# RG-LRU block, differential attention and two gated convolutional feed-forward layers

A Trainium2 kernel in Tile, and a series of changes to it. Each change is traced through the code, then its result is given.

The kernel walks one list of weight units; in iteration `i` it issues `load` for a unit ahead, `cutw` for a nearer one, the deferred stages that `S.run_due(i)` finds due, and then the unit's matmuls into a `pacc` tile. Outside the sums of squares and the transposes, each float32 operand of TensorE is split into a high and a low float32r part, and three matmuls per block of at most 128 rows form the product. ScalarE makes the high parts and the activations, VectorE the low parts, the evacuations of `pacc` and the scans, GpSimd the state copies and some products, and the SP queue the weight loads. Stages hang on a unit through `S.chain` or `S.at` with a lag in units, and `S.force` runs pending stages early when a key is missing. Under `tc.manual_schedule()` each engine receives its instructions in code order; tile dependencies and slot releases supply the waits between engines.

## The inputs

The reference program's inputs, by name, type and shape:

~~~text
x_prompt: float32 [1, 256, 2048]
x_sample: float32 [1, 32, 2048]
state_rglru_conv: float32 [1, 1, 3, 2048]
state_rglru_h: float32 [1, 1, 2048]
cache_attn_k: float32 [1, 1, 256, 16, 128]
cache_attn_v: float32 [1, 1, 256, 8, 256]
state_ffn_conv: float32 [2, 1, 2, 11264]
rg_norm: float32 [1, 2048]
rg_w_in: float32 [1, 2048, 4096]
rg_conv_w: float32 [1, 4, 2048]
rg_conv_b: float32 [1, 2048]
rg_gate_w: float32 [1, 16, 128, 256]
rg_gate_b: float32 [1, 16, 256]
rg_log_lambda: float32 [1, 2048]
rg_w_out: float32 [1, 2048, 2048]
at_norm: float32 [1, 2048]
at_w_qkv: float32 [1, 2048, 6144]
at_lambda: float32 [1, 4, 128]
at_subln: float32 [1, 256]
at_w_out: float32 [1, 2048, 2048]
ffn_norm: float32 [2, 2048]
ffn_w_up: float32 [2, 2048, 11264]
ffn_conv_w: float32 [2, 3, 11264]
ffn_conv_b: float32 [2, 11264]
ffn_w_down: float32 [2, 5632, 2048]
final_norm: float32 [2048]
~~~

## The kernel

This version passes the check below.

~~~python
import math
from contextlib import ExitStack
import numpy as np
import concourse.bacc as bacc
import concourse.bass as bass
import concourse.tile as tile
from concourse import bass_utils, mybir
from concourse.masks import make_identity
F32 = mybir.dt.float32
F32R = mybir.dt.float32r
I32 = mybir.dt.int32
AF = mybir.ActivationFunctionType
OP = mybir.AluOpType
AX = mybir.AxisListType
P = 128
D = 2048
NS, NP = 32, 256
T = NS + NP
KC = D // P
DFF = 5632
NF = DFF // P
HALF = NF // 2
NH = 8
EPS = 1e-6
NEG = -1e30
LAM0 = 0.8 - 0.6 * math.exp(-0.3 * 1)
SCALE = 128.0 ** -0.5
REC_W = 296
REC_N = 292
REC_P = 36
UP_W = 292
UP_N = 290
UP_P = 34
RG_COLS = {}
FF_COLS = {}
def _cols(table, parts):
    off = 0
    for name, n in parts:
        table[name] = (off, n)
        off += n
    return off
N_RG = _cols(RG_COLS, [("norm", KC), ("cw", 4 * KC), ("cb", KC), ("gb", 2 * KC), ("ll", KC),
                       ("h0", KC), ("hist", 3 * KC), ("an", KC), ("sub", 2), ("fin", KC)])
N_FF = _cols(FF_COLS, [("n0", KC), ("n1", KC)]
             + [(f"{k}{l}", n * 2 * NF) for l in range(2) for k, n in (("w", 3), ("b", 1), ("h", 2))])
class Stream:
    def __init__(self):
        self.units = []
        self.pending = []
        self.done = set()
        self.seq = 0
    def at(self, due, fn):
        self.pending.append((due, self.seq, fn))
        self.seq += 1
    def chain(self, base, *stages):
        if stages:
            lag, fn = stages[0]
            def run():
                fn()
                self.chain(base, *stages[1:])
            self.at(base + lag, run)
    def run_due(self, now):
        while True:
            ready = [e for e in self.pending if e[0] <= now]
            if not ready:
                return
            e = min(ready, key=lambda a: (a[0], a[1]))
            self.pending.remove(e)
            e[2]()
    def force(self, keys):
        while any(k not in self.done for k in keys):
            e = min(self.pending, key=lambda a: (a[0], a[1]))
            self.pending.remove(e)
            e[2]()
def trunk(ctx, tc, d, prefetch=3, ahead=2):
    nc = tc.nc
    S = Stream()
    const = ctx.enter_context(tc.tile_pool(name="const", bufs=1))
    main = ctx.enter_context(tc.tile_pool(name="main", bufs=1))
    wpool = ctx.enter_context(tc.tile_pool(name="wpool", bufs=3))
    com = ctx.enter_context(tc.tile_pool(name="com", bufs=2))
    pacc = ctx.enter_context(tc.tile_pool(name="pacc", bufs=4, space=bass.MemoryType.PSUM))
    psS = ctx.enter_context(tc.tile_pool(name="psS", bufs=1, space=bass.MemoryType.PSUM))
    psA = ctx.enter_context(tc.tile_pool(name="psA", bufs=2, space=bass.MemoryType.PSUM))
    x = [main.tile([P, T], F32, tag=f"x{c}", name=f"x{c}") for c in range(KC)]
    xh = [main.tile([P, T], F32R, tag=f"xh{c}", name=f"xh{c}") for c in range(KC)]
    xl = [main.tile([P, T], F32R, tag=f"xl{c}", name=f"xl{c}") for c in range(KC)]
    Hh = [main.tile([P, T], F32R, tag=f"Hh{c}", name=f"Hh{c}") for c in range(KC)]
    Hl = [main.tile([P, T], F32R, tag=f"Hl{c}", name=f"Hl{c}") for c in range(KC)]
    crg = const.tile([P, N_RG], F32, tag="crg", name="crg")
    cff = const.tile([P, N_FF], F32, tag="cff", name="cff")
    ones = const.tile([P, P], F32, tag="ones", name="ones")
    ident = const.tile([P, P], F32, tag="ident", name="ident")
    lamb = const.tile([P, 4, P], F32, tag="lamb", name="lamb")
    lam = const.tile([P, 4], F32, tag="lam", name="lam")
    spc = const.tile([P, 6, KC], F32, tag="spc", name="spc")
    subc = const.tile([P, 2], F32, tag="subc", name="subc")
    st_conv = const.tile([P, KC, 2, 3], F32, tag="st_conv", name="st_conv")
    st_h = const.tile([P, KC, 2], F32, tag="st_h", name="st_h")
    st_ff = const.tile([P, 2 * NF, 2, 2], F32, tag="st_ff", name="st_ff")
    recbuf = [const.tile([P, REC_W], F32, tag=f"rec{i}", name=f"rec{i}") for i in range(2)]
    upbuf = [const.tile([P, UP_W], F32, tag=f"up{i}", name=f"up{i}") for i in range(3)]
    def rg(name, i, n=1):
        o = RG_COLS[name][0] + i
        return crg[:, o:o + n]
    def ff(name, i, n=1):
        o = FF_COLS[name][0] + i
        return cff[:, o:o + n]
    def r32(t):
        return t.bitcast(F32)
    def split(hi, lo, src):
        nc.scalar.activation(hi, src, AF.Copy)
        nc.vector.tensor_sub(lo, src, r32(hi))
    def norm_hi(c, gcol):
        nc.scalar.activation(xh[c], x[c], AF.Copy, scale=gcol)
    def norm_lo(c, gcol, key):
        nc.vector.scalar_tensor_tensor(xl[c], x[c], gcol, r32(xh[c]), op0=OP.mult, op1=OP.subtract)
        S.done.add((key, c))
    acc_box = {}
    def norm_sq(c):
        sq = com.tile([P, T], F32, tag="sq", name="sq")
        nc.scalar.activation(sq, x[c], AF.Square)
        if c == 0:
            acc_box["a"] = com.tile([P, T], F32, tag="ssq", name="ssq", bufs=1)
            nc.gpsimd.tensor_copy(acc_box["a"], sq)
        else:
            nc.gpsimd.tensor_add(acc_box["a"], acc_box["a"], sq)
    def rsqrt_row(total, n, tag, bufs):
        v = com.tile([P, T], F32, tag="nv", name="nv", bufs=1)
        z = com.tile([P, T], F32, tag="nz", name="nz", bufs=1)
        y = com.tile([P, T], F32, tag=tag, name=tag, bufs=bufs)
        nc.vector.tensor_scalar(v, total, 1.0 / n, EPS, op0=OP.mult, op1=OP.add)
        nc.vector.tensor_scalar(y.bitcast(I32), v.bitcast(I32), -0.5, float(0x5F3759DF),
                                op0=OP.mult, op1=OP.add)
        for _ in range(3):
            nc.vector.tensor_mul(z, y, y)
            nc.vector.scalar_tensor_tensor(z, z, -0.5, v, op0=OP.mult, op1=OP.mult)
            nc.vector.scalar_tensor_tensor(y, z, 1.5, y, op0=OP.add, op1=OP.mult)
        return y
    rb_box = {}
    def norm_row(key):
        ps = psA.tile([P, 512], F32, tag="A", name="ssq_ps")
        nc.tensor.matmul(ps[:, :T], ones, acc_box["a"], start=True, stop=True)
        rb_box["r"] = rsqrt_row(ps[:, :T], D, "rb", 1)
        S.done.add((key, "r"))
    def evac_scaled(dst, ps, key):
        S.force([(key, "r")])
        nc.vector.tensor_mul(dst, ps, rb_box["r"][:, :ps.shape[-1]])
    def tile_units(src, m, k0, cuts, hi, lo, need, done):
        st = {"ps": None}
        out = []
        n = sum(cuts)
        a = 0
        for w in cuts:
            ks = list(range(a, a + w))
            out.append(dict(src=src[m, :, (k0 + a) * P:(k0 + a + w) * P], ks=ks, hi=hi, lo=lo, st=st,
                            first=a == 0, last=a + w == n, need=[need(k) for k in ks], done=done,
                            pre=None))
            a += w
        return out
    def phase(tiles, group):
        out = []
        head, rest = tiles[:group], tiles[group:]
        for i in range(max(len(t) for t in head)):
            for t in head:
                if i < len(t):
                    out.append(t[i])
        for t in rest:
            out += t
        S.units += out
        return out
    def residual_done(m, gcol, key, final):
        def done(i, ps):
            def s1():
                nc.vector.tensor_add(x[m], x[m], ps[:, :T])
                if final is None:
                    return
                if final:
                    norm_sq(m)
                    nc.scalar.activation(x[m], x[m], AF.Copy, scale=gcol)
                    S.done.add((key, m))
                    return
                norm_hi(m, gcol)
                norm_sq(m)
                S.at(i + 2, lambda: norm_lo(m, gcol, key))
            S.at(i + 1, s1)
            if final is not None and m == KC - 1:
                S.at(i + 3, lambda: norm_row(key))
        return done
    rgp_cm = tc.tile_pool(name="rgp", bufs=2)
    rgp = rgp_cm.__enter__()
    pools = {"rg": (rgp_cm, rgp)}
    rgs = {}
    gws = {}
    def gate_weights_load(g):
        raw = rgp.tile([P, 512], F32, tag="gwr", name="gwr", bufs=1)
        nc.sync.dma_start(raw, d["w_gate"][g])
        gws[g] = [raw]
    def gate_weights_split(g):
        hi = rgp.tile([P, 512], F32R, tag="gwh", name="gwh")
        lo = rgp.tile([P, 512], F32R, tag="gwl", name="gwl")
        split(hi, lo, gws[g][0])
        gws[g] = [hi, lo]
    def rec_done(n):
        def done(i, ps):
            buf = recbuf[n % 2]
            e = rgs[n] = {}
            g, k = n // 2, n % 2
            def s1():
                nc.gpsimd.tensor_copy(buf[:, 0:3], rg("hist", 3 * n, 3))
                S.force([("n0", "r")])
                rb = rb_box["r"]
                nc.vector.tensor_mul(buf[:, 3:35], ps[:, 0:NS], rb[:, 0:NS])
                nc.vector.tensor_mul(buf[:, 39:295], ps[:, NS:T], rb[:, NS:T])
                e["xc"] = rgp.tile([P, REC_N], F32, tag="xc", name="xc", bufs=3)
                nc.scalar.activation(e["xc"], buf[:, 0:REC_N], AF.Identity,
                                     scale=rg("cw", n), bias=rg("cb", n))
                nc.gpsimd.tensor_copy(st_conv[:, n, 0, :], buf[:, 292:295])
                nc.gpsimd.tensor_copy(st_conv[:, n, 1, :], buf[:, 32:35])
            def s2():
                for t in range(1, 4):
                    nc.vector.scalar_tensor_tensor(e["xc"], buf[:, t:t + REC_N], rg("cw", t * KC + n),
                                                   e["xc"], op0=OP.mult, op1=OP.add)
                e["h"] = rgp.tile([P, REC_N], F32R, tag="xch", name="xch")
                nc.scalar.activation(e["h"], e["xc"], AF.Copy)
                if k == 0:
                    gate_weights_split(g)
            def s3():
                e["l"] = rgp.tile([P, REC_N], F32R, tag="xcl", name="xcl")
                nc.vector.tensor_sub(e["l"], e["xc"], r32(e["h"]))
            def s4():
                gp = psS.tile([P, 2, 512], F32, tag="S", name="gate_ps")
                wh, wl = gws[g]
                for j in range(2):
                    c0 = (2 * k + j) * P
                    o = gp[:, j, :REC_N]
                    nc.tensor.matmul(o, wh[:, c0:c0 + P], e["h"], start=True, stop=False)
                    nc.tensor.matmul(o, wh[:, c0:c0 + P], e["l"], start=False, stop=False)
                    nc.tensor.matmul(o, wl[:, c0:c0 + P], e["h"], start=False, stop=True)
                r = rgp.tile([P, REC_N], F32, tag="r", name="r", bufs=2)
                e["i"] = rgp.tile([P, REC_N], F32, tag="ip", name="ip", bufs=4)
                nc.scalar.activation(r, gp[:, 0, :REC_N], AF.Sigmoid, bias=rg("gb", 2 * n))
                nc.scalar.activation(e["i"], gp[:, 1, :REC_N], AF.Sigmoid, bias=rg("gb", 2 * n + 1))
                e["t"] = rgp.tile([P, REC_N], F32, tag="t", name="t", bufs=4)
                nc.scalar.activation(e["t"], r, AF.Tanh, scale=spc[:, 0, n:n + 1])
                nc.gpsimd.tensor_mul(e["i"], e["i"], e["xc"])
            def s5():
                e["q"] = rgp.tile([P, REC_N], F32, tag="q", name="q", bufs=2)
                e["a"] = rgp.tile([P, REC_N], F32, tag="a", name="a", bufs=4)
                nc.vector.tensor_scalar(e["q"], e["t"], 1.0, None, op0=OP.add)
                nc.vector.reciprocal(e["q"], e["q"])
                nc.vector.tensor_scalar(e["a"], e["q"], 2.0, -1.0, op0=OP.mult, op1=OP.add)
                nc.gpsimd.tensor_mul(e["i"], e["i"], e["q"])
            stages = [(1, s1), (2, s2), (3, s3), (4, s4), (5, s5)]
            if k == 1:
                def s6():
                    for q in (n - 1, n):
                        u = rgs[q]
                        nc.scalar.activation(u["t"], u["t"], AF.Sqrt, scale=4.0)
                        nc.gpsimd.tensor_mul(u["i"], u["i"], u["t"])
                def s7(q):
                    def f():
                        u = rgs[q]
                        u["hs"] = rgp.tile([P, T], F32, tag="hs", name="hs", bufs=3)
                        nc.vector.tensor_tensor_scan(u["hs"][:, 0:NS], u["a"][:, 0:NS], u["i"][:, 0:NS],
                                                     rg("h0", q), op0=OP.mult, op1=OP.add)
                        nc.vector.tensor_tensor_scan(u["hs"][:, NS:T], u["a"][:, REC_P:REC_N],
                                                     u["i"][:, REC_P:REC_N], 0.0,
                                                     op0=OP.mult, op1=OP.add)
                        nc.gpsimd.tensor_copy(st_h[:, q, :], u["hs"][:, NS - 1:T:NP])
                        S.done.add(("hs", q))
                    return f
                stages += [(6, s6), (7, s7(n - 1)), (7, s7(n))]
            S.chain(i, *stages)
        return done
    def gate_done(n):
        def done(i, ps):
            e = {}
            k = n % 2
            def s1():
                e["y"] = rgp.tile([P, T], F32, tag="y", name="y", bufs=3)
                evac_scaled(e["y"], ps[:, :T], "n0")
            def s2():
                nc.scalar.activation(e["y"], e["y"], AF.Gelu_apprx_tanh)
            def s3():
                S.force([("hs", n)])
                nc.gpsimd.tensor_mul(e["y"], e["y"], rgs[n]["hs"])
            def s4():
                nc.scalar.activation(Hh[n], e["y"], AF.Copy)
            def s5():
                nc.vector.tensor_sub(Hl[n], e["y"], r32(Hh[n]))
                S.done.add(("H0", n))
            w = 0 if k else 2
            S.chain(i, (1, s1), (2 + w, s2), (3 + w, s3), (4 + w, s4), (4 + w, s5))
        return done
    ffx = {}
    def up_done(l, half, j, branch, pair):
        def done(i, ps):
            f = branch * NF + half * HALF + j
            key = f"n{2 * l + 1}"
            def s1():
                buf = pair.setdefault(("buf", branch), upbuf[ffx["n"] % 3])
                ffx["n"] += 1
                nc.gpsimd.tensor_copy(buf[:, 0:2], ff(f"h{l}", 2 * f, 2))
                S.force([(key, "r")])
                rb = rb_box["r"]
                nc.vector.tensor_mul(buf[:, 2:34], ps[:, 0:NS], rb[:, 0:NS])
                nc.vector.tensor_mul(buf[:, 36:292], ps[:, NS:T], rb[:, NS:T])
                c = pair[branch] = ffx["pool"].tile([P, UP_N], F32, tag=f"c{branch}", name="c")
                nc.scalar.activation(c, buf[:, 0:UP_N], AF.Identity,
                                     scale=ff(f"w{l}", f), bias=ff(f"b{l}", f))
                nc.gpsimd.tensor_copy(st_ff[:, f, 0, :], buf[:, 290:292])
                nc.gpsimd.tensor_copy(st_ff[:, f, 1, :], buf[:, 32:34])
            def s2():
                c, buf = pair[branch], pair[("buf", branch)]
                for t in range(1, 3):
                    nc.vector.scalar_tensor_tensor(c, buf[:, t:t + UP_N], ff(f"w{l}", t * 2 * NF + f), c,
                                                   op0=OP.mult, op1=OP.add)
            def s3():
                nc.scalar.activation(pair[0], pair[0], AF.Gelu_apprx_tanh)
            def s3b():
                h = pair["h"] = ffx["pool"].tile([P, T], F32, tag="h", name="h")
                g, u = pair[0], pair[1]
                nc.vector.tensor_mul(h[:, 0:NS], g[:, 0:NS], u[:, 0:NS])
                nc.vector.tensor_mul(h[:, NS:T], g[:, UP_P:UP_N], u[:, UP_P:UP_N])
                nc.scalar.activation(ffx["h"][j], h, AF.Copy)
            def s4():
                nc.vector.tensor_sub(ffx["l"][j], pair["h"], r32(ffx["h"][j]))
                S.done.add((("up", l, half), j))
            if branch == 0:
                S.chain(i, (1, s1), (2, s2), (3, s3))
            else:
                S.chain(i, (1, s1), (2, s2), (3, s3b), (4, s4))
        return done
    at = {}
    def head_cache_load(h):
        p = at["pool"]
        kr = p.tile([P, 2, NP], F32, tag="kr", name="kr", bufs=1)
        vr = p.tile([P, 2, NP], F32, tag="vr", name="vr", bufs=1)
        nc.sync.dma_start(kr, d["cache_k"][h])
        nc.sync.dma_start(vr, d["cache_v"][h])
        at[("cr", h)] = (kr, vr)
    def head_cache_split(h):
        p = at["pool"]
        kr, vr = at[("cr", h)]
        for nm, src in (("k", kr), ("v", vr)):
            hi = p.tile([P, 2, NP], F32R, tag=f"c{nm}h", name="ch", bufs=1)
            lo = p.tile([P, 2, NP], F32R, tag=f"c{nm}l", name="cl", bufs=1)
            split(hi, lo, src)
            at[("c" + nm, h)] = (hi, lo)
    def qk_done(h, which, j):
        def done(i, ps):
            e = {}
            def s1():
                if which == "q" and j == 0:
                    head_cache_load(h)
                p = at["pool"]
                e["f"] = p.tile([P, T], F32, tag="qkf", name="qkf", bufs=3)
                evac_scaled(e["f"], ps[:, :T], "n2")
                e["h"] = p.tile([P, T], F32R, tag=f"{which}h{j}", name="qkh", bufs=1)
                nc.scalar.activation(e["h"], e["f"], AF.Copy)
            def s2():
                p = at["pool"]
                e["l"] = p.tile([P, T], F32R, tag=f"{which}l{j}", name="qkl", bufs=1)
                nc.vector.tensor_sub(e["l"], e["f"], r32(e["h"]))
                at[(which, h, j)] = (e["h"], e["l"])
                if which == "k" and j == 0:
                    head_cache_split(h)
            S.chain(i, (1, s1), (2, s2))
            if which == "k":
                S.at(i + 3, lambda: nc.sync.dma_start(d["o_k"][2 * h + j], e["f"]))
                if j == 1:
                    S.chain(i, (4, lambda: scores(h)), (5, lambda: softmax(h)), (6, lambda: combine(h)),
                            (8, lambda: probs_t(h)), (9, lambda: probs_lo(h)))
        return done
    def mm3(o, a, b, start=True, stop=True):
        (ah, al), (bh, bl) = a, b
        nc.tensor.matmul(o, ah, bh, start=start, stop=False)
        nc.tensor.matmul(o, ah, bl, start=False, stop=False)
        nc.tensor.matmul(o, al, bh, start=False, stop=stop)
    def cut(pair, *sl):
        return tuple(t[sl] for t in pair)
    def scores(h):
        al = slice(None)
        sp = psS.tile([P, 2, 512], F32, tag="S", name="sc_ps")
        at[("sp", h)] = sp
        at[("ss", h)] = []
        for j in range(2):
            q, k = at[("q", h, j)], at[("k", h, j)]
            mm3(sp[:, j, 0:128], cut(q, al, slice(32, 160)), cut(k, al, slice(32, 160)))
            mm3(sp[:, j, 128:384], cut(q, al, slice(160, 288)), cut(k, al, slice(32, 288)))
            ss = psA.tile([P, 512], F32, tag="A", name="ss_ps")
            ck = cut(at[("ck", h)], al, j)
            mm3(ss[:, 0:256], cut(q, al, slice(0, 128)), ck)
            mm3(ss[:, 256:288], cut(q, al, slice(0, 128)), cut(k, al, slice(0, 32)))
            at[("ss", h)].append(ss)
        nc.vector.memset(sp[0:64, :, 64:128], NEG)
        nc.vector.memset(sp[0:64, :, 320:384], NEG)
    def softmax(h):
        p = at["pool"]
        sp, ss = at[("sp", h)], at[("ss", h)]
        mx = p.tile([P, 6], F32, tag="mx", name="mx")
        sm = p.tile([P, 6], F32, tag="sm", name="sm")
        mxs = p.tile([P, 2], F32, tag="mxs", name="mxs")
        sms = p.tile([P, 2], F32, tag="sms", name="sms")
        nc.vector.tensor_reduce(mx[:, 0:2], sp[:, :, 0:128], axis=AX.X, op=OP.max)
        nc.vector.tensor_reduce(mx[:, 2:4], sp[:, :, 128:384], axis=AX.X, op=OP.max)
        nc.vector.tensor_scalar(mx[:, 0:4], mx[:, 0:4], -SCALE, None, op0=OP.mult)
        for j in range(2):
            nc.vector.tensor_reduce(mxs[0:NS, j:j + 1], ss[j][0:NS, 0:T], axis=AX.X, op=OP.max)
        nc.vector.tensor_scalar(mxs[0:NS], mxs[0:NS], -SCALE, None, op0=OP.mult)
        pp = p.tile([P, 2, 384], F32, tag="pp", name="pp", bufs=1)
        pps = p.tile([P, 2, T], F32, tag="pps", name="pps", bufs=1)
        for b, (lo, hi) in enumerate(((0, 128), (128, 384))):
            for j in range(2):
                c = 2 * b + j
                nc.scalar.activation(pp[:, j, lo:hi], sp[:, j, lo:hi], AF.Exp, scale=SCALE,
                                     bias=mx[:, c:c + 1], accum_out=sm[:, c:c + 1])
        for j in range(2):
            nc.scalar.activation(pps[0:NS, j, :], ss[j][0:NS, 0:T], AF.Exp, scale=SCALE,
                                 bias=mxs[0:NS, j:j + 1], accum_out=sms[0:NS, j:j + 1])
        at[("p", h)] = (pp, pps, sm, sms)
    def combine(h):
        pp, pps, sm, sms = at[("p", h)]
        nc.vector.reciprocal(sm[:, 0:4], sm[:, 0:4])
        nc.vector.reciprocal(sms[0:NS], sms[0:NS])
        for c in (1, 3):
            nc.vector.tensor_scalar(sm[:, c:c + 1], sm[:, c:c + 1], lam[:, 3:4], None, op0=OP.mult)
        nc.vector.tensor_scalar(sms[0:NS, 1:2], sms[0:NS, 1:2], lam[0:NS, 3:4], None, op0=OP.mult)
        for b, (lo, hi) in enumerate(((0, 128), (128, 384))):
            nc.vector.tensor_scalar(pp[:, 0, lo:hi], pp[:, 0, lo:hi], sm[:, 2 * b:2 * b + 1], None,
                                    op0=OP.mult)
            nc.vector.scalar_tensor_tensor(pp[:, 0, lo:hi], pp[:, 1, lo:hi], sm[:, 2 * b + 1:2 * b + 2],
                                           pp[:, 0, lo:hi], op0=OP.mult, op1=OP.add)
        nc.vector.tensor_scalar(pps[0:NS, 0, :], pps[0:NS, 0, :], sms[0:NS, 0:1], None, op0=OP.mult)
        nc.vector.scalar_tensor_tensor(pps[0:NS, 0, :], pps[0:NS, 1, :], sms[0:NS, 1:2],
                                       pps[0:NS, 0, :], op0=OP.mult, op1=OP.add)
    def probs_t(h):
        p = at["pool"]
        pp, pps = at[("p", h)][:2]
        tp = psA.tile([P, 512], F32, tag="A", name="pt_ps")
        for b in range(2):
            nc.tensor.transpose(tp[:, 32 * b:32 * b + 32], pps[0:NS, 0, 128 * b:128 * b + 128],
                                ident[0:NS, 0:NS])
        for b in range(3):
            nc.tensor.transpose(tp[:, 64 + 128 * b:192 + 128 * b], pp[:, 0, 128 * b:128 * b + 128], ident)
        nc.tensor.transpose(tp[0:NS, 448:480], pps[0:NS, 0, 256:288], ident[0:NS, 0:NS])
        hi = p.tile([P, 480], F32R, tag="pth", name="pth", bufs=1)
        lo = p.tile([P, 480], F32R, tag="ptl", name="ptl", bufs=1)
        nc.scalar.activation(hi[:, 0:448], tp[:, 0:448], AF.Copy)
        nc.scalar.activation(hi[0:NS, 448:480], tp[0:NS, 448:480], AF.Copy)
        at[("pt", h)] = (hi, lo, tp)
    def probs_lo(h):
        hi, lo, tp = at[("pt", h)]
        nc.vector.tensor_sub(lo[:, 0:448], tp[:, 0:448], r32(hi)[:, 0:448])
        nc.vector.tensor_sub(lo[0:NS, 448:480], tp[0:NS, 448:480], r32(hi)[0:NS, 448:480])
        S.done.add(("pt", h))
    def v_done(h, e_):
        def done(i, ps):
            def s1():
                f = at["pool"].tile([P, T], F32, tag="vf", name="vf")
                evac_scaled(f, ps[:, :T], "n2")
                at[("vf", h, e_)] = f
            def s2():
                f = at[("vf", h, e_)]
                if e_ == 0:
                    for nm, w in (("v0", P), ("v1", P), ("vs", NS)):
                        for z in "hl":
                            at[(nm, h, z)] = at["pool"].tile([P, 256], F32R, tag=nm + z, name=nm + z, bufs=1)
                tp = psA.tile([P, 512], F32, tag="A", name="vt_ps")
                nc.tensor.transpose(tp[:, 0:128], f[:, 32:160], ident)
                nc.tensor.transpose(tp[:, 128:256], f[:, 160:288], ident)
                nc.tensor.transpose(tp[0:NS, 256:384], f[:, 0:32], ident)
                c = slice(128 * e_, 128 * e_ + 128)
                for nm, w, o in (("v0", P, 0), ("v1", P, 128), ("vs", NS, 256)):
                    hi, lo = at[(nm, h, "h")], at[(nm, h, "l")]
                    nc.scalar.activation(hi[0:w, c], tp[0:w, o:o + 128], AF.Copy)
                    nc.vector.tensor_sub(lo[0:w, c], tp[0:w, o:o + 128], r32(hi)[0:w, c])
            S.chain(i, (1, s1), (4 - e_, s2))
            S.at(i + 3, lambda: nc.sync.dma_start(d["o_v"][2 * h + e_], at[("vf", h, e_)]))
            if e_ == 1:
                S.chain(i, (7, lambda: av(h)), (9, lambda: subln(h)))
        return done
    def av(h):
        S.force([("pt", h)])
        p = at["pool"]
        pt = at[("pt", h)][:2]
        cv = at[("cv", h)]
        al = slice(None)
        at[("o", h)] = []
        sqs = []
        for e_ in range(2):
            c = slice(128 * e_, 128 * e_ + 128)
            o = psA.tile([P, 512], F32, tag="A", name="o_ps")
            v0 = tuple(at[("v0", h, z)][:, c] for z in "hl")
            v1 = tuple(at[("v1", h, z)][:, c] for z in "hl")
            vs = tuple(at[("vs", h, z)][0:NS, c] for z in "hl")
            mm3(o[:, 0:32], cut(cv, al, 0, c), cut(pt, al, slice(0, 32)), stop=False)
            mm3(o[:, 0:32], cut(cv, al, 1, c), cut(pt, al, slice(32, 64)), start=False, stop=False)
            mm3(o[:, 0:32], vs, cut(pt, slice(0, NS), slice(448, 480)), start=False)
            mm3(o[:, 32:160], v0, cut(pt, al, slice(64, 192)))
            mm3(o[:, 160:288], v0, cut(pt, al, slice(192, 320)), stop=False)
            mm3(o[:, 160:288], v1, cut(pt, al, slice(320, 448)), start=False)
            sq = p.tile([P, T], F32, tag="osq", name="osq")
            nc.scalar.activation(sq, o[:, :T], AF.Square)
            os_ = p.tile([P, T], F32, tag="os", name="os")
            nc.scalar.activation(os_, o[:, :T], AF.Copy, scale=subc[:, e_:e_ + 1])
            at[("o", h)].append(os_)
            sqs.append(sq)
        nc.gpsimd.tensor_add(sqs[0], sqs[0], sqs[1])
        at[("osq", h)] = sqs[0]
    def subln(h):
        ps = psA.tile([P, 512], F32, tag="A", name="osq_ps")
        nc.tensor.matmul(ps[:, :T], ones, at[("osq", h)], start=True, stop=True)
        r = rsqrt_row(ps[:, :T], 256, "ro", 1)
        for e_ in range(2):
            c = 2 * h + e_
            os_ = at[("o", h)][e_]
            nc.vector.tensor_mul(os_, os_, r)
            split(Hh[c], Hl[c], os_)
            S.done.add(("H1", c))
    def need_of(key):
        return lambda k: (key, k)
    tiles = []
    for g in range(KC // 2):
        for n in (2 * g, 2 * g + 1):
            tiles.append(tile_units(d["w_in"], KC + n, 0, [8, 8], xh, xl, need_of("n0"), rec_done(n)))
            if n % 2 == 0:
                tiles[-1][0]["load"] = (lambda g=g: gate_weights_load(g))
        for n in (2 * g, 2 * g + 1):
            tiles.append(tile_units(d["w_in"], n, 0, [8, 8], xh, xl, need_of("n0"), gate_done(n)))
    phase(tiles, 4)
    def open_pool(name, old):
        def f():
            if old:
                cm = pools.pop(old)[0]
                cm.__exit__(None, None, None)
            cm = tc.tile_pool(name=name, bufs=2)
            pools[name] = (cm, cm.__enter__())
        return f
    phase([tile_units(d["w_rg_out"], m, 0, [8, 8], Hh, Hl, need_of("H0"),
                           residual_done(m, ff("n0", m), "n1", False)) for m in range(KC)], 4)
    def ffn(l, nkey_next, gnext, final, old):
        name = f"ffn{l}"
        def begin():
            open_pool(name, old)()
            p = pools[name][1]
            ffx["pool"] = p
            ffx["n"] = 0
            ffx["h"] = Hh + [p.tile([P, T], F32R, tag=f"Hh{c}", name="Hhx", bufs=1) for c in range(KC, HALF)]
            ffx["l"] = Hl + [p.tile([P, T], F32R, tag=f"Hl{c}", name="Hlx", bufs=1) for c in range(KC, HALF)]
            for b in upbuf:
                nc.gpsimd.memset(b[:, 34:36], 0.0)
        for half in range(2):
            tiles = []
            for j in range(HALF):
                pair = {}
                for br in range(2):
                    m = br * NF + half * HALF + j
                    tiles.append(tile_units(d[f"w_up{l}"], m, 0, [8, 8], xh, xl, need_of(f"n{2 * l + 1}"),
                                            up_done(l, half, j, br, pair)))
            us = phase(tiles, 4 if half == 0 else 1)
            if half == 0:
                us[0]["pre"] = begin
            hi, lo = LazyList(ffx, "h"), LazyList(ffx, "l")
            phase([tile_units(d[f"w_dn{l}"], m, half * HALF, [8, 7, 7], hi, lo, need_of(("up", l, half)),
                              residual_done(m, gnext(m), nkey_next, None if half == 0 else final))
                   for m in range(KC)], 4)
    class LazyList:
        def __init__(self, box, key):
            self.box, self.key = box, key
        def __getitem__(self, i):
            return self.box[self.key][i]
    ffn(0, "n2", lambda m: rg("an", m), False, "rg")
    def attn_begin():
        nc.scalar.dma_start(d["o_ffn0"], st_ff.rearrange("p f s r -> p (f s r)"))
        open_pool("attn", "ffn0")()
        at["pool"] = pools["attn"][1]
    tiles = []
    for h in range(NH):
        for w, base in (("q", 0), ("k", KC)):
            for j in range(2):
                tiles.append(tile_units(d["w_qkv"], base + 2 * h + j, 0, [8, 8], xh, xl, need_of("n2"),
                                        qk_done(h, w, j)))
        for e_ in range(2):
            tiles.append(tile_units(d["w_qkv"], 2 * KC + 2 * h + e_, 0, [8, 8], xh, xl, need_of("n2"),
                                    v_done(h, e_)))
    ua = phase(tiles, 4)
    ua[0]["pre"] = attn_begin
    phase([tile_units(d["w_at_out"], m, 0, [8, 6, 2] if m < 4 else [8, 8], Hh, Hl, need_of("H1"),
                      residual_done(m, ff("n1", m), "n3", False)) for m in range(KC)], 4)
    ffn(1, "n4", lambda m: rg("fin", m), True, "attn")
    units = S.units
    def load(u):
        u["raw"] = wpool.tile([P, 1024], F32, tag="wr", name="wr", bufs=4)
        n = len(u["ks"]) * P
        nc.sync.dma_start(u["raw"][:, :n], u["src"])
        if u.get("load"):
            u["load"]()
    def cutw(u):
        n = len(u["ks"]) * P
        u["wh"] = wpool.tile([P, 1024], F32R, tag="wh", name="wh")
        u["wl"] = wpool.tile([P, 1024], F32R, tag="wl", name="wl")
        split(u["wh"][:, :n], u["wl"][:, :n], u["raw"][:, :n])
    nc.vector.memset(ones, 1.0)
    for b in recbuf:
        nc.gpsimd.memset(b, 0.0)
    nc.sync.dma_start(crg, d["p_rg"])
    nc.sync.dma_start(x[0], d["x"][0])
    load(units[0])
    for c in range(1, 8):
        nc.sync.dma_start(x[c], d["x"][c])
    load(units[1])
    for c in range(8, KC):
        nc.sync.dma_start(x[c], d["x"][c])
    load(units[2])
    nc.scalar.dma_start(lamb, d["p_lam"].partition_broadcast(P))
    nc.scalar.dma_start(cff, d["p_ff"])
    make_identity(nc, ident)
    cutw(units[0])
    for c in range(8):
        norm_hi(c, rg("norm", c))
        norm_lo(c, rg("norm", c), "n0")
    cutw(units[1])
    def late_x():
        for c in range(KC):
            if c >= 8:
                norm_hi(c, rg("norm", c))
                norm_lo(c, rg("norm", c), "n0")
        for c in range(KC):
            norm_sq(c)
    def coef():
        l = rg("ll", 0, KC)
        o, e, s, s2, q, _ = (spc[:, i, :] for i in range(6))
        nc.scalar.activation(e, l, AF.Abs)
        nc.scalar.activation(e, e, AF.Exp, scale=-1.0)
        nc.vector.tensor_scalar(s, e, 2.0, None, op0=OP.add)
        nc.vector.reciprocal(s, s)
        nc.vector.tensor_mul(s, s, e)
        nc.vector.tensor_mul(s2, s, s)
        nc.vector.memset(q, 1.0 / 17)
        for k in range(7, -1, -1):
            nc.vector.tensor_mul(q, q, s2)
            nc.vector.tensor_scalar(q, q, 1.0 / (2 * k + 1), None, op0=OP.add)
        nc.vector.tensor_mul(q, q, s)
        nc.vector.tensor_scalar(o, l, -1.0, 0.0, op0=OP.mult, op1=OP.max)
        nc.vector.scalar_tensor_tensor(o, q, 2.0, o, op0=OP.mult, op1=OP.add)
        nc.vector.tensor_scalar(o, o, 4.0, None, op0=OP.mult)
    def lam_setup():
        pr = lamb[:, 0:4:2, :]
        nc.vector.tensor_mul(pr, lamb[:, 0:4:2, :], lamb[:, 1:4:2, :])
        nc.vector.tensor_reduce(lam[:, 0:2], pr, axis=AX.X, op=OP.add)
        nc.scalar.activation(lam[:, 0:2], lam[:, 0:2], AF.Exp)
        nc.vector.tensor_sub(lam[:, 2:3], lam[:, 1:2], lam[:, 0:1])
        nc.vector.tensor_scalar(lam[:, 3:4], lam[:, 2:3], -LAM0, None, op0=OP.add)
        nc.vector.tensor_scalar(subc, rg("sub", 0, 2), 1.0 - LAM0, None, op0=OP.mult)
    S.at(1, late_x)
    S.at(3, lambda: norm_row("n0"))
    S.at(4, coef)
    S.at(4, lam_setup)
    rg_end = 64 + 14
    def rg_states():
        nc.scalar.dma_start(d["o_conv"], st_conv.rearrange("p c s r -> p (c s r)"))
        nc.scalar.dma_start(d["o_h"], st_h.rearrange("p c s -> p (c s)"))
    S.at(rg_end, rg_states)
    dma_ptr, cut_ptr = 3, 2
    for i, u in enumerate(units):
        while dma_ptr < len(units) and dma_ptr <= i + prefetch:
            load(units[dma_ptr])
            dma_ptr += 1
        while cut_ptr < len(units) and cut_ptr <= i + ahead:
            cutw(units[cut_ptr])
            cut_ptr += 1
        S.run_due(i)
        if u["pre"]:
            u["pre"]()
        S.force(u["need"])
        if u["first"]:
            u["st"]["ps"] = pacc.tile([P, 512], F32, tag="acc", name="acc")
        ps = u["st"]["ps"]
        nk = len(u["ks"])
        for z, k in enumerate(u["ks"]):
            o = ps[:, :T]
            wh, wl = u["wh"][:, z * P:(z + 1) * P], u["wl"][:, z * P:(z + 1) * P]
            h, lo = u["hi"][k], u["lo"][k]
            nc.tensor.matmul(o, wh, h, start=u["first"] and z == 0, stop=False)
            nc.tensor.matmul(o, wh, lo, start=False, stop=False)
            nc.tensor.matmul(o, wl, h, start=False, stop=u["last"] and z == nk - 1)
        if u["last"]:
            u["done"](i, ps)
    S.run_due(10 ** 9)
    rb = rb_box["r"]
    for c in range(KC):
        eng = nc.gpsimd if c % 3 == 2 else nc.vector
        eng.tensor_mul(x[c], x[c], rb)
        nc.sync.dma_start(d["y"][c], x[c])
    nc.scalar.dma_start(d["o_ffn1"], st_ff.rearrange("p f s r -> p (f s r)"))
    for cm, _ in list(pools.values())[::-1]:
        cm.__exit__(None, None, None)
def build(arrays, outs):
    nc = bacc.Bacc("TRN2", target_bir_lowering=False, num_devices=1)
    d = {}
    for k, a in arrays.items():
        d[k] = nc.dram_tensor(k, a.shape, mybir.dt.from_np(a.dtype), kind="ExternalInput").ap()
    for k, s in outs.items():
        d[k] = nc.dram_tensor(k, s, F32, kind="ExternalOutput").ap()
    with tile.TileContext(nc) as tc, ExitStack() as ctx:
        with tc.manual_schedule():
            trunk(ctx, tc, d)
    nc.finalize()
    return nc
def vec(a):
    a = a.reshape(-1, a.shape[-1] // P, P)
    return a.transpose(2, 0, 1).reshape(P, -1)
def rows(a):
    a = a.reshape(a.shape[0], -1, P)
    return a.transpose(2, 1, 0).reshape(P, -1)
def weight(a):
    k, m = a.shape
    return np.ascontiguousarray(
        a.reshape(k // P, P, m // P, P).transpose(2, 1, 0, 3)).reshape(m // P, P, k)
def kernel(x_prompt, x_sample, state_rglru_conv, state_rglru_h, cache_attn_k, cache_attn_v,
           state_ffn_conv, rg_norm, rg_w_in, rg_conv_w, rg_conv_b, rg_gate_w, rg_gate_b,
           rg_log_lambda, rg_w_out, at_norm, at_w_qkv, at_lambda, at_subln, at_w_out,
           ffn_norm, ffn_w_up, ffn_conv_w, ffn_conv_b, ffn_w_down, final_norm):
    g = {k: np.asarray(v) for k, v in locals().items()}
    a = {}
    xt = np.concatenate([g["x_sample"][0], g["x_prompt"][0]], axis=0)
    a["x"] = np.ascontiguousarray(xt.T).reshape(KC, P, T)
    a["p_rg"] = np.ascontiguousarray(np.concatenate([
        vec(g["rg_norm"]), vec(g["rg_conv_w"][0]), vec(g["rg_conv_b"]),
        rows(g["rg_gate_b"][0].reshape(KC, 2, P).transpose(1, 0, 2).reshape(2, D)),
        vec(g["rg_log_lambda"]), vec(g["state_rglru_h"][0]), rows(g["state_rglru_conv"][0, 0]),
        vec(g["at_norm"]), vec(g["at_subln"]), vec(g["final_norm"][None])], axis=1))
    parts = [vec(g["ffn_norm"][0:1]), vec(g["ffn_norm"][1:2])]
    for l in range(2):
        parts += [vec(g["ffn_conv_w"][l]), vec(g["ffn_conv_b"][l:l + 1]), rows(g["state_ffn_conv"][l, 0])]
    a["p_ff"] = np.ascontiguousarray(np.concatenate(parts, axis=1))
    a["p_lam"] = np.ascontiguousarray(g["at_lambda"][0])
    a["w_gate"] = np.ascontiguousarray(
        g["rg_gate_w"][0].reshape(KC // 2, 2, P, 256).transpose(0, 2, 1, 3)).reshape(KC // 2, P, 512)
    a["w_in"] = weight(g["rg_w_in"][0])
    a["w_rg_out"] = weight(g["rg_w_out"][0])
    a["w_qkv"] = weight(g["at_w_qkv"][0])
    a["w_at_out"] = weight(g["at_w_out"][0])
    for l in range(2):
        a[f"w_up{l}"] = weight(g["ffn_w_up"][l])
        a[f"w_dn{l}"] = weight(g["ffn_w_down"][l])
    a["cache_k"] = np.ascontiguousarray(
        g["cache_attn_k"][0, 0].reshape(NP, NH, 2, P).transpose(1, 3, 2, 0))
    a["cache_v"] = np.ascontiguousarray(
        g["cache_attn_v"][0, 0].reshape(2, P, NH, 256).transpose(2, 1, 0, 3))
    outs = {"y": (KC, P, T), "o_conv": (P, KC * 6), "o_h": (P, KC * 2), "o_k": (2 * NH, P, T),
            "o_v": (2 * NH, P, T), "o_ffn0": (P, 8 * NF), "o_ffn1": (P, 8 * NF)}
    nc = build(a, outs)
    res = bass_utils.run_bass_kernel_spmd(nc, [a], core_ids=[0]).results[0]
    r = {k: np.asarray(res[k]) for k in outs}
    y = r["y"].reshape(D, T).T
    conv = r["o_conv"].reshape(P, KC, 2, 3).transpose(2, 3, 1, 0).reshape(2, 1, 1, 3, D)
    hst = r["o_h"].reshape(P, KC, 2).transpose(2, 1, 0).reshape(2, 1, 1, D)
    k = r["o_k"].reshape(D, T).T
    v = r["o_v"].reshape(D, T).T
    fc = np.stack([r[f"o_ffn{l}"].reshape(P, 2 * NF, 2, 2).transpose(2, 3, 1, 0).reshape(2, 2, 2 * DFF)
                   for l in range(2)])
    c = np.ascontiguousarray
    return (c(y[NS:][None]), c(y[:NS][None]),
            c(conv[0]), c(hst[1]), c(k[NS:].reshape(1, 1, NP, 2 * NH, P)),
            c(v[NS:].reshape(1, 1, NP, NH, 256)), c(fc[:, 0][:, None]),
            c(conv[1]), c(hst[0]), c(k[:NS].reshape(1, 1, NS, 2 * NH, P)),
            c(v[:NS].reshape(1, 1, NS, NH, 256)), c(fc[:, 1][:, None]))
~~~

## The check

Each version is built for the chip and then run in the instruction-level simulator with its race detector on. The run must end, and the outputs must be finite and agree with the reference within bounds. A version can fail by a data race (a PSUM bank conflict among them), a semaphore race, a deadlock, NaN or inf, wrong values, a read of memory that it has not written, or a refusal by the build. The simulator fills memory that was never written with NaN and refuses most reads of bytes that still belong to an earlier tile. Tile gives a tile its slot at its first write; tiles of one tag take their slots in the order in which the code first writes them, while other ready work may be reordered; a deadlock over slots is found when the kernel is built.

## Change 1, to the kernel above

~~~diff
--- before.py
+++ after.py
@@ -72,12 +72,12 @@
             e = min(self.pending, key=lambda a: (a[0], a[1]))
             self.pending.remove(e)
             e[2]()
-def trunk(ctx, tc, d, prefetch=3, ahead=2):
+def trunk(ctx, tc, d, prefetch=5, ahead=3):
     nc = tc.nc
     S = Stream()
     const = ctx.enter_context(tc.tile_pool(name="const", bufs=1))
     main = ctx.enter_context(tc.tile_pool(name="main", bufs=1))
-    wpool = ctx.enter_context(tc.tile_pool(name="wpool", bufs=3))
+    wpool = ctx.enter_context(tc.tile_pool(name="wpool", bufs=4))
     com = ctx.enter_context(tc.tile_pool(name="com", bufs=2))
     pacc = ctx.enter_context(tc.tile_pool(name="pacc", bufs=4, space=bass.MemoryType.PSUM))
     psS = ctx.enter_context(tc.tile_pool(name="psS", bufs=1, space=bass.MemoryType.PSUM))
@@ -91,7 +91,6 @@
     cff = const.tile([P, N_FF], F32, tag="cff", name="cff")
     ones = const.tile([P, P], F32, tag="ones", name="ones")
     ident = const.tile([P, P], F32, tag="ident", name="ident")
-    lamb = const.tile([P, 4, P], F32, tag="lamb", name="lamb")
     lam = const.tile([P, 4], F32, tag="lam", name="lam")
     spc = const.tile([P, 6, KC], F32, tag="spc", name="spc")
     subc = const.tile([P, 2], F32, tag="subc", name="subc")
@@ -190,10 +189,11 @@
     rgp_cm = tc.tile_pool(name="rgp", bufs=2)
     rgp = rgp_cm.__enter__()
     pools = {"rg": (rgp_cm, rgp)}
+    lamb = rgp.tile([P, 4, P], F32, tag="lamb", name="lamb", bufs=1)
     rgs = {}
     gws = {}
     def gate_weights_load(g):
-        raw = rgp.tile([P, 512], F32, tag="gwr", name="gwr", bufs=1)
+        raw = rgp.tile([P, 512], F32, tag="gwr", name="gwr", bufs=2)
         nc.sync.dma_start(raw, d["w_gate"][g])
         gws[g] = [raw]
     def gate_weights_split(g):
~~~

The change deepens weight prefetch to five units and splitting to four units in flight, gives `wpool` four buffers and `gwr` two, and moves `lamb` from `const` into `rgp`. Two things are to be checked: whether all pools open together fit in SBUF in the recurrent, feed-forward and attention phases, and whether the four `wr` slots are freed by `cutw` before the deeper `load` calls need them.

Per partition, `const` without `lamb` takes 14.3 KiB, the 80 tiles of `main` 90, `wpool` with four slots each of `wr`, `wh` and `wl` 48, and `com` 7.9, together 160.2. `rgp` with two `gwr` and `lamb` needs 47.3, `attn` 46.4 and an `ffn` pool 20.4. `open_pool` exits the old pool before entering the next, so the peak is 207.5 KiB, below the 208 KiB or so that the Trainium skill's SBUF page counts as usable. `lamb` is last read by `lam_setup` in iteration 4; `rgp` closes at unit 96.

Iteration i loads unit i+5 into the `wr` slot of unit i+1, whose `cutw` was issued in iteration i-2. At the start, loads 4 and 5 reuse the slots of units 0 and 1, cut before the loop.

`cutw` of unit i+3 reuses the `wh` of unit i-1, whose matmuls are already issued. The second gate load, in iteration 3, has its own `gwr`. All these waits point back in the code, so no circle forms.

Verdict: it passes the check.

Result: the version passed the check.

## Change 2, to the kernel above

~~~diff
--- before.py
+++ after.py
@@ -357,6 +357,8 @@
                 p = at["pool"]
                 e["f"] = p.tile([P, T], F32, tag="qkf", name="qkf", bufs=3)
                 evac_scaled(e["f"], ps[:, :T], "n2")
+                if which == "k":
+                    nc.sync.dma_start(d["o_k"][2 * h + j], e["f"])
                 e["h"] = p.tile([P, T], F32R, tag=f"{which}h{j}", name="qkh", bufs=1)
                 nc.scalar.activation(e["h"], e["f"], AF.Copy)
             def s2():
@@ -366,12 +368,11 @@
                 at[(which, h, j)] = (e["h"], e["l"])
                 if which == "k" and j == 0:
                     head_cache_split(h)
-            S.chain(i, (1, s1), (2, s2))
-            if which == "k":
-                S.at(i + 3, lambda: nc.sync.dma_start(d["o_k"][2 * h + j], e["f"]))
-                if j == 1:
-                    S.chain(i, (4, lambda: scores(h)), (5, lambda: softmax(h)), (6, lambda: combine(h)),
-                            (8, lambda: probs_t(h)), (9, lambda: probs_lo(h)))
+            stages = [(1, s1), (2, s2)]
+            if which == "k" and j == 1:
+                stages += [(3, lambda: scores(h)), (4, lambda: softmax(h)), (5, lambda: combine(h)),
+                           (6, lambda: probs_t(h)), (7, lambda: probs_lo(h))]
+            S.chain(i, *stages)
         return done
     def mm3(o, a, b, start=True, stop=True):
         (ah, al), (bh, bl) = a, b
@@ -389,13 +390,13 @@
             q, k = at[("q", h, j)], at[("k", h, j)]
             mm3(sp[:, j, 0:128], cut(q, al, slice(32, 160)), cut(k, al, slice(32, 160)))
             mm3(sp[:, j, 128:384], cut(q, al, slice(160, 288)), cut(k, al, slice(32, 288)))
+            nc.vector.memset(sp[0:64, j, 64:128], NEG)
+            nc.vector.memset(sp[0:64, j, 320:384], NEG)
             ss = psA.tile([P, 512], F32, tag="A", name="ss_ps")
             ck = cut(at[("ck", h)], al, j)
             mm3(ss[:, 0:256], cut(q, al, slice(0, 128)), ck)
             mm3(ss[:, 256:288], cut(q, al, slice(0, 128)), cut(k, al, slice(0, 32)))
             at[("ss", h)].append(ss)
-        nc.vector.memset(sp[0:64, :, 64:128], NEG)
-        nc.vector.memset(sp[0:64, :, 320:384], NEG)
     def softmax(h):
         p = at["pool"]
         sp, ss = at[("sp", h)], at[("ss", h)]
@@ -460,6 +461,7 @@
             def s1():
                 f = at["pool"].tile([P, T], F32, tag="vf", name="vf")
                 evac_scaled(f, ps[:, :T], "n2")
+                nc.sync.dma_start(d["o_v"][2 * h + e_], f)
                 at[("vf", h, e_)] = f
             def s2():
                 f = at[("vf", h, e_)]
~~~

The change issues `o_k` and `o_v` stores from `s1`, keeps the later `o_v` store, moves `scores` through `probs_lo` earlier, and masks `sp` per `j`. Two things are to be checked: whether the two `psA` slots can serve `ss`, `probs_t` and the transposes of `v_done` in the new order, and whether both stores of `vf` to `o_v` are ordered and read live data.

Let B be a head's first unit. Its last k unit is B+7, so `scores` runs at B+10, `softmax` at B+11, `combine` at B+12, `probs_t` at B+13 and `probs_lo` at B+14. The two `ss` tiles fill `psA` at B+10 and are last read at B+11. At B+13 the first `vt_ps` and the tile of `probs_t` take the two free slots. At B+14 the second `vt_ps` takes the first one's slot, whose copies and subtractions were issued at B+13, and `probs_lo` reads the other. `av`, at B+18, finds both released. Each memset of `sp` follows both `mm3` calls of its own `j`, which fill a bank of their own.

`at[("vf", h, e_)]` is set at lag 1 and the second store reads it at lag 3. The tag `vf` has two slots; the next head's first write, at B+22, follows the last readers of its slot, issued at B+12 and B+13. The second store is a tracked write after write, and both carry the same bytes.

Verdict: it passes the check.

Result: the version passed the check.

## Change 3, to the kernel above

~~~diff
--- before.py
+++ after.py
@@ -72,7 +72,7 @@
             e = min(self.pending, key=lambda a: (a[0], a[1]))
             self.pending.remove(e)
             e[2]()
-def trunk(ctx, tc, d, prefetch=3, ahead=2):
+def trunk(ctx, tc, d, prefetch=5, ahead=3):
     nc = tc.nc
     S = Stream()
     const = ctx.enter_context(tc.tile_pool(name="const", bufs=1))
@@ -193,7 +193,7 @@
     rgs = {}
     gws = {}
     def gate_weights_load(g):
-        raw = rgp.tile([P, 512], F32, tag="gwr", name="gwr", bufs=1)
+        raw = rgp.tile([P, 512], F32, tag="gwr", name="gwr", bufs=2)
         nc.sync.dma_start(raw, d["w_gate"][g])
         gws[g] = [raw]
     def gate_weights_split(g):
~~~

The change raises `prefetch` to five and `ahead` to three and gives `gwr` two buffers, while `wh` and `wl` keep three and `wr` four. Two things are to be checked: whether each `wh` and `wl` slot that `cutw` takes can be released without waiting on work queued behind that `cutw`, and whether the four `wr` slots suffice for loads issued five units ahead.

With `ahead=3`, iteration i issues `cutw` for unit i+3 before `S.run_due(i)`. Three `wh` slots mean that it takes unit i's slot, which is not free before unit i's own matmuls are done. Units 464 to 499 are `w_at_out`, and the cuts `[8, 6, 2]` make unit 472 need `("H1", 14)` and `("H1", 15)`. Head 7's last value unit is 463, so lag 9 puts `subln(7)` in `S.run_due(472)`.

In iteration 472 the copy of `cutw` for unit 475 finds the slots held by 472, 473 and 474. It waits for the matmuls of 472; these wait for `split(Hh[c], Hl[c], os_)` in `subln(7)`. That split stands behind the stalled copy on ScalarE, and `rsqrt_row` behind the stalled subtraction on VectorE. The Trainium skill's PSUM page calls both queues strict FIFO. The circle is closed and the build deadlocks.

The four `wr` slots suffice by themselves: unit i+5 reuses the slot of i+1, cut in iteration i-2. Once 475 stays uncut, 475 to 478 hold all four, and the load of 479 stops too.

Verdict: it deadlocks.

Result: the version deadlocked.

~~~text
DeadlockException: Deadlock detected!
Tile wh_18287 (needed by I-18289, InstActivation from kernel.py::112) is waiting for a slot of tag 'wh' (without tag= or offset=, a tile's tag is its name) of pool 'wpool' (bufs=3); all of that tag's slots are held by wh_18168, wh_18192, wh_18263.
Tile wr_18337 (needed by I-18338, InstDMACopy from kernel.py::597) is waiting for a slot of tag 'wr' (without tag= or offset=, a tile's tag is its name) of pool 'wpool' (bufs=4); all of that tag's slots are held by wr_18190, wr_18261, wr_18285, wr_18319.
If the tiles on a line above must be live at the same time, raise bufs= for their tag or give some of them another tag.
  line 755, in kernel: nc = build(a, outs)
  line 707, in build: with tile.TileContext(nc) as tc, ExitStack() as ctx:
~~~

## Change 4, on top of change 1

~~~diff
--- before.py
+++ after.py
@@ -77,7 +77,7 @@
     S = Stream()
     const = ctx.enter_context(tc.tile_pool(name="const", bufs=1))
     main = ctx.enter_context(tc.tile_pool(name="main", bufs=1))
-    wpool = ctx.enter_context(tc.tile_pool(name="wpool", bufs=4))
+    wpool = ctx.enter_context(tc.tile_pool(name="wpool", bufs=3))
     com = ctx.enter_context(tc.tile_pool(name="com", bufs=2))
     pacc = ctx.enter_context(tc.tile_pool(name="pacc", bufs=4, space=bass.MemoryType.PSUM))
     psS = ctx.enter_context(tc.tile_pool(name="psS", bufs=1, space=bass.MemoryType.PSUM))
~~~

The change returns the default buffer count of `wpool` from four to three, leaving `prefetch=5`, `ahead=3` and four `wr` buffers. Two things are to be checked: whether the loads five units ahead always find a `wr` slot that an earlier `cutw` frees, and whether the matmuls that free a `wh` or `wl` slot depend on nothing queued after the `cutw` that waits for it.

`load` in iteration i asks for a `wr` slot for unit i+5, the one unit i+1 used. `cutw` of unit i+1 was issued in iteration i-2, so four slots are enough as long as every `cutw` proceeds.

`wh` and `wl` inherit `bufs=3`. In iteration i, `cutw` of unit i+3 therefore needs the slot of unit i, whose matmuls come later in that same iteration, after `S.run_due(i)`. The QKV units end at 463, and `subln(7)` has lag 9 from there, so it runs in `S.run_due(472)`. Unit 472 is the third part of `[8, 6, 2]` for m = 0 and reads `Hh[14]` and `Hh[15]`, which that `subln` writes.

So `cutw` of 475 waits for a slot among 472, 473 and 474; the oldest is freed by the matmuls of 472; those need the ScalarE copy into `Hh[14]`; and that copy is queued behind the copy of `cutw` on the same in-order queue. Nothing moves. Units 475 to 478 then keep all four `wr` slots, which stops the load of 479. The build deadlocks.

Verdict: it deadlocks.

Result: the version deadlocked.

~~~text
DeadlockException: Deadlock detected!
Tile wh_18287 (needed by I-18289, InstActivation from kernel.py::111) is waiting for a slot of tag 'wh' (without tag= or offset=, a tile's tag is its name) of pool 'wpool' (bufs=3); all of that tag's slots are held by wh_18168, wh_18192, wh_18263.
Tile wr_18337 (needed by I-18338, InstDMACopy from kernel.py::597) is waiting for a slot of tag 'wr' (without tag= or offset=, a tile's tag is its name) of pool 'wpool' (bufs=4); all of that tag's slots are held by wr_18190, wr_18261, wr_18285, wr_18319.
If the tiles on a line above must be live at the same time, raise bufs= for their tag or give some of them another tag.
  line 755, in kernel: nc = build(a, outs)
  line 707, in build: with tile.TileContext(nc) as tc, ExitStack() as ctx:
~~~

## Change 5, on top of change 1

~~~diff
--- before.py
+++ after.py
@@ -193,7 +193,7 @@
     rgs = {}
     gws = {}
     def gate_weights_load(g):
-        raw = rgp.tile([P, 512], F32, tag="gwr", name="gwr", bufs=2)
+        raw = rgp.tile([P, 512], F32, tag="gwr", name="gwr", bufs=1)
         nc.sync.dma_start(raw, d["w_gate"][g])
         gws[g] = [raw]
     def gate_weights_split(g):
~~~

The change returns the gate weight buffer `gwr` from two slots to one, with `prefetch=5` and `ahead=3` kept. Two things are to be checked: whether `gate_weights_split` can free `gwr` without needing any weight load queued behind the next `gate_weights_load`, and whether each `gate_weights_split(g)` reads the raw weights of its own `g`.

The first four tiles are interleaved, so `rec_done(0)` fires at unit 4 and its `s2`, which calls `gate_weights_split(0)`, runs in `S.run_due(6)`. With `prefetch=5`, `load` of unit 8 is issued in iteration 3: first its weights, then `gate_weights_load(1)`. The only `gwr` slot still holds pair 0, so this DMA waits for the split of pair 0.

The Trainium skill's DMA page says that a semaphore wait is made by the issuing sequencer before dispatch. SP therefore stops at that DMA, and the load of unit 9, issued in iteration 4, stays behind it. `ahead=3` puts `cutw` of unit 9 in iteration 6, ahead of `S.run_due(6)`. Its ScalarE copy waits for unit 9's weights, and the copy of `gate_weights_split(0)` is queued behind it. The gate DMA waits for the split, the split for `cutw`, `cutw` for the load of unit 9, and that load for the gate DMA: a deadlock.

The second place is in order: `gws[g] = [raw]` is keyed by `g`, and the split reads `gws[g][0]`.

Verdict: it deadlocks.

Result: the version deadlocked.

~~~text
DeadlockException: Deadlock detected!
Tile gwr_403 (needed by I-404, InstDMACopy from kernel.py::197) is waiting for a slot of tag 'gwr' (without tag= or offset=, a tile's tag is its name) of pool 'rgp' (bufs=1); all of that tag's slots are held by gwr_184.
If the tiles on a line above must be live at the same time, raise bufs= for their tag or give some of them another tag.
  line 755, in kernel: nc = build(a, outs)
  line 707, in build: with tile.TileContext(nc) as tc, ExitStack() as ctx:
~~~

## Change 6, on top of change 2

~~~diff
--- before.py
+++ after.py
@@ -327,10 +327,13 @@
             def s4():
                 nc.vector.tensor_sub(ffx["l"][j], pair["h"], r32(ffx["h"][j]))
                 S.done.add((("up", l, half), j))
+            S.at(i + 1, s1)
+            S.at(i + 2, s2)
             if branch == 0:
-                S.chain(i, (1, s1), (2, s2), (3, s3))
+                S.at(i + 3, s3)
             else:
-                S.chain(i, (1, s1), (2, s2), (3, s3b), (4, s4))
+                S.at(i + 3, s3b)
+                S.at(i + 4, s4)
         return done
     at = {}
     def head_cache_load(h):
@@ -478,10 +481,10 @@
                     hi, lo = at[(nm, h, "h")], at[(nm, h, "l")]
                     nc.scalar.activation(hi[0:w, c], tp[0:w, o:o + 128], AF.Copy)
                     nc.vector.tensor_sub(lo[0:w, c], tp[0:w, o:o + 128], r32(hi)[0:w, c])
-            S.chain(i, (1, s1), (4 - e_, s2))
-            S.at(i + 3, lambda: nc.sync.dma_start(d["o_v"][2 * h + e_], at[("vf", h, e_)]))
+            stages = [(1, s1), (2, s2)]
             if e_ == 1:
-                S.chain(i, (7, lambda: av(h)), (9, lambda: subln(h)))
+                stages += [(5, lambda: av(h)), (6, lambda: subln(h))]
+            S.chain(i, *stages)
         return done
     def av(h):
         S.force([("pt", h)])
~~~

The change registers the stages of `up_done` separately through `S.at`, drops the later `o_v` store, and runs `s2` of `v_done`, `av` and `subln` earlier. Two things are to be checked: whether the `up_done` stages of a pair still run in dependency order under `run_due` and `force`, and whether the two `psA` slots serve `softmax`, `probs_t` and the `v_done` transposes in the new order.

In `up_done`, branch 0 ends at unit i0 and branch 1 at a later unit i1. `s3b` is due at i1+3 and needs `s3`, due at i0+3, and branch 1's `s2`, due at i1+2; `s4` follows at i1+4. `run_due` takes the smallest due first, so each stage follows what it reads. A `force` could pull stages only if its key were missing. `norm_row("n1")` runs at 98 and the first `s1` at 101; for `n3` they are 502 and 505. The last `s4` of a half runs five iterations before the down unit that needs it. Every `force` in the feed-forward and attention phases finds its keys done.

Let B be a head's first unit. `scores` fills both `psA` slots at B+10. At B+11 `softmax` was registered before the first `s2` of `v_done`, so the `ss` tiles are read before `vt_ps` asks. At B+13 `probs_t` and the second `vt_ps` find the two slots released by B+11. `probs_lo` reads at B+14, `av` allocates at B+16 and `subln` at B+17. The `o_v` store in `s1` remains.

Verdict: it passes the check.

Result: the version passed the check.

## Change 7, on top of change 2

~~~diff
--- before.py
+++ after.py
@@ -368,11 +368,14 @@
                 at[(which, h, j)] = (e["h"], e["l"])
                 if which == "k" and j == 0:
                     head_cache_split(h)
-            stages = [(1, s1), (2, s2)]
+            S.at(i + 1, s1)
+            S.at(i + 2, s2)
             if which == "k" and j == 1:
-                stages += [(3, lambda: scores(h)), (4, lambda: softmax(h)), (5, lambda: combine(h)),
-                           (6, lambda: probs_t(h)), (7, lambda: probs_lo(h))]
-            S.chain(i, *stages)
+                S.at(i + 3, lambda: scores(h))
+                S.at(i + 4, lambda: softmax(h))
+                S.at(i + 5, lambda: combine(h))
+                S.at(i + 6, lambda: probs_t(h))
+                S.at(i + 7, lambda: probs_lo(h))
         return done
     def mm3(o, a, b, start=True, stop=True):
         (ah, al), (bh, bl) = a, b
@@ -478,10 +481,11 @@
                     hi, lo = at[(nm, h, "h")], at[(nm, h, "l")]
                     nc.scalar.activation(hi[0:w, c], tp[0:w, o:o + 128], AF.Copy)
                     nc.vector.tensor_sub(lo[0:w, c], tp[0:w, o:o + 128], r32(hi)[0:w, c])
-            S.chain(i, (1, s1), (4 - e_, s2))
-            S.at(i + 3, lambda: nc.sync.dma_start(d["o_v"][2 * h + e_], at[("vf", h, e_)]))
+            S.at(i + 1, s1)
+            S.at(i + 2, s2)
             if e_ == 1:
-                S.chain(i, (7, lambda: av(h)), (9, lambda: subln(h)))
+                S.at(i + 5, lambda: av(h))
+                S.at(i + 6, lambda: subln(h))
         return done
     def av(h):
         S.force([("pt", h)])
~~~

The change registers the stages of `qk_done` and `v_done` separately through `S.at`, drops the later `o_v` store, and runs the transposes, `av` and `subln` earlier. Two things are to be checked: whether no stage runs before the one it depends on when `S.force` is called inside a stage, and whether each `psA` tile is released by work issued ahead of whatever waits for its slot.

All stages now enter the pending list at once with different dues, and `run_due` picks by due and then sequence. Only a `force` with a missing key could run a later stage inside an earlier one. `evac_scaled` asks for `("n2", "r")`: `norm_row` runs at 370 and the first `s1` of `qk_done` at 373. With B a head's first unit, `av` asks for `("pt", h)` at B+16, and `probs_lo` set it at B+14. Both calls return at once, so lag order is execution order. The store in `s1` still writes `o_v`.

`scores` takes both `psA` slots for `ss` at B+10. At B+11 `softmax`, registered at unit B+7, precedes the first `s2` of `v_done`, registered at B+9; the `ss` readers are therefore issued before `vt_ps` needs a slot. At B+13 `probs_t` and the second `vt_ps` take the two slots, last used at B+11. `probs_lo` ends one at B+14 and the copies and subtractions at B+13 end the other. `av` takes both at B+16, and `subln` at B+17 reuses the first `o_ps`, already read by `av`.

Verdict: it passes the check.

Result: the version passed the check.

## Change 8, on top of change 2

~~~diff
--- before.py
+++ after.py
@@ -478,10 +478,10 @@
                     hi, lo = at[(nm, h, "h")], at[(nm, h, "l")]
                     nc.scalar.activation(hi[0:w, c], tp[0:w, o:o + 128], AF.Copy)
                     nc.vector.tensor_sub(lo[0:w, c], tp[0:w, o:o + 128], r32(hi)[0:w, c])
-            S.chain(i, (1, s1), (4 - e_, s2))
-            S.at(i + 3, lambda: nc.sync.dma_start(d["o_v"][2 * h + e_], at[("vf", h, e_)]))
+            stages = [(1, s1), (2, s2)]
             if e_ == 1:
-                S.chain(i, (7, lambda: av(h)), (9, lambda: subln(h)))
+                stages += [(5, lambda: av(h)), (6, lambda: subln(h))]
+            S.chain(i, *stages)
         return done
     def av(h):
         S.force([("pt", h)])
~~~

The change drops the later `o_v` store and, within the same chain, runs `s2` of `v_done` at lag two, `av` at five and `subln` at six. Two things are to be checked: whether the `vt_ps` tiles get `psA` slots while `ss_ps` and `pt_ps` are held, and whether `av` finds its `pt`, `cv` and value tiles written and not yet overwritten for another head.

Let B be a head's first unit. At B+10 `scores` runs before the first `s1` of `v_done`, because it was registered in `S.run_due(B+9)` and `s1` only after that unit's matmuls. `softmax` thus gets the lower sequence number for B+11, and its reads of both `ss` tiles are issued before the first `vt_ps` is allocated. At B+12 `combine` likewise precedes the second `s1`, so at B+13 `probs_t` comes first. It and the second `vt_ps` use the two slots whose readers ended at B+11. `probs_lo` finishes with `pt_ps` at B+14.

`av` runs at B+16, after `probs_lo` has marked `("pt", h)`, so its `force` does nothing. The value tiles are written at B+11 and B+13 and next at B+23. `cv` is split by B+8 and next at B+19; `pth` and `ptl` are next written at B+25 and B+26. One slot each is enough, since `av` reads them all at B+16. `subln` at B+17 follows `av`, and the store in `s1` fills `o_v`.

Verdict: it passes the check.

Result: the version passed the check.

## Change 9, on top of change 1

~~~diff
--- before.py
+++ after.py
@@ -72,7 +72,7 @@
             e = min(self.pending, key=lambda a: (a[0], a[1]))
             self.pending.remove(e)
             e[2]()
-def trunk(ctx, tc, d, prefetch=5, ahead=3):
+def trunk(ctx, tc, d, prefetch=4, ahead=3):
     nc = tc.nc
     S = Stream()
     const = ctx.enter_context(tc.tile_pool(name="const", bufs=1))
@@ -91,6 +91,7 @@
     cff = const.tile([P, N_FF], F32, tag="cff", name="cff")
     ones = const.tile([P, P], F32, tag="ones", name="ones")
     ident = const.tile([P, P], F32, tag="ident", name="ident")
+    lamb = const.tile([P, 4, P], F32, tag="lamb", name="lamb")
     lam = const.tile([P, 4], F32, tag="lam", name="lam")
     spc = const.tile([P, 6, KC], F32, tag="spc", name="spc")
     subc = const.tile([P, 2], F32, tag="subc", name="subc")
@@ -189,7 +190,6 @@
     rgp_cm = tc.tile_pool(name="rgp", bufs=2)
     rgp = rgp_cm.__enter__()
     pools = {"rg": (rgp_cm, rgp)}
-    lamb = rgp.tile([P, 4, P], F32, tag="lamb", name="lamb", bufs=1)
     rgs = {}
     gws = {}
     def gate_weights_load(g):
@@ -592,7 +592,7 @@
     ffn(1, "n4", lambda m: rg("fin", m), True, "attn")
     units = S.units
     def load(u):
-        u["raw"] = wpool.tile([P, 1024], F32, tag="wr", name="wr", bufs=4)
+        u["raw"] = wpool.tile([P, 1024], F32, tag="wr", name="wr", bufs=3)
         n = len(u["ks"]) * P
         nc.sync.dma_start(u["raw"][:, :n], u["src"])
         if u.get("load"):
~~~

The change lowers `prefetch` to four, cuts `wr` to three buffers, and moves `lamb` from `rgp` back to `const`. Two things are to be checked: whether each `load` four units ahead reuses a `wr` slot whose `cutw` is already issued, start-up included, and whether the pools with `lamb` held for the whole kernel still fit in SBUF in every phase.

Loads 0, 1 and 2 fill the three `wr` slots, and units 0 and 1 are cut before the loop. Iteration 0 loads units 3 and 4 into those two slots and then cuts units 2 and 3. Iteration 1 loads unit 5 into unit 2's slot. In general, iteration i loads unit i+4 into the slot of unit i+1, whose `cutw` was issued in iteration i-2. Each load waits only on earlier code. `cutw` of unit i+3 has four `wh` slots and reuses that of unit i-1, whose matmuls are issued. The gate load of pair 1, in iteration 4, goes into the second `gwr` slot and needs no split.

With `lamb` back, `const` takes 16.3 KiB per partition; `main` takes 90, `wpool` 12 + 16 + 16 = 44 and `com` 7.9, so 158.2 are held throughout. `rgp` adds 45.3, an `ffn` pool 20.4 and `attn` 46.4, and one of them is open at a time. The peak is 204.6 KiB in attention, below the usable 208 or so.

Verdict: it passes the check.

Result: the version passed the check.
